# Two-stream transformer stack of four layers, then two multi-branch layers

A Trainium2 kernel in Tile, and a series of changes to it. Each change is traced through the code, then its result is given.

The 256 rows are processed as two streams of 128 rows; `stream(0)` and `stream(1)` are generators that yield the index of the weight unit they need next, and the final loop keeps stream 1 `LAG` = 4 positions behind stream 0. `ensure` loads units in index order on the sync queue into `raw` (3 slots) and splits each into a high part `H` and a low part `L` (7 slots each), which the streams' matmuls read. Every `gemm` accumulates split products in a PSUM `mm` tile, while transposes, scores and attention products use `w` tiles; each stream has two slots of either tag. Attention stages are put in a queue per stream and emitted from `tick` between the units of later products. Slots and semaphores are assigned by the scheduler from tile accesses, and the single-slot tags `gg` and `gb` carry in turn the memory rows, the norm gains and some mask tables.

## The inputs

The reference program's inputs, by name, type and shape:

~~~text
x: float32 [1, 256, 1024]
mem: float32 [1, 256, 1024]
positions: int32 [1, 256]
mem_ln_g: float32 [1024]
mem_ln_b: float32 [1024]
w_in_a: float32 [2, 1024, 3144]
idx_kn_g: float32 [2, 64]
idx_kn_b: float32 [2, 64]
w_in_b: float32 [1, 1024, 2560]
w_in_c: float32 [1, 1024, 2560]
w_mem_kv: float32 [4, 1024, 512]
w_out: float32 [4, 1024, 1024]
ln1_g: float32 [4, 1024]
ln1_b: float32 [4, 1024]
w_gate_up: float32 [4, 1024, 5632]
w_down: float32 [4, 2816, 1024]
ln2_g: float32 [4, 1024]
ln2_b: float32 [4, 1024]
p_2: float32 [2, 1, 256, 256]
positions_2: int32 [1, 256]
rel_bias_2: float32 [32, 12]
norm_pre_2: float32 [2, 1024]
norm_post_2: float32 [2, 1024]
w_in_2: float32 [2, 1024, 7328]
da_lambda_2: float32 [2, 4, 64]
da_subln_2: float32 [2, 128]
mla_q_norm_2: float32 [2, 256]
mla_w_qb_2: float32 [2, 256, 768]
mla_kv_norm_2: float32 [2, 128]
mla_w_kvb_2: float32 [2, 128, 1024]
sw_sinks_2: float32 [2, 8]
w_br_a_2: float32 [2, 512, 1024]
w_br_b_2: float32 [2, 512, 1024]
w_br_c_2: float32 [2, 512, 1024]
w_out_2: float32 [2, 1024, 1024]
w_ple_gate_2: float32 [2, 1024, 1024]
w_ple_proj_2: float32 [2, 256, 1024]
~~~

## The kernel

This version passes the check below. Parts that the changes do not touch are left out, as marked.

~~~python
import heapq
import math
from contextlib import ExitStack
import numpy as np
import concourse.bass as bass
import concourse.tile as tile
from concourse import mybir
from concourse._compat import with_exitstack
F32 = mybir.dt.float32
F32R = mybir.dt.float32r
I32 = mybir.dt.int32
AF = mybir.ActivationFunctionType
ALU = mybir.AluOpType
AX = mybir.AxisListType
P = 128
DEPTH = 4
DEPTH_2 = 2
D = 1024
DFF = 2816
ALPHA = (2 * DEPTH) ** 0.25
LN_EPS = 1e-5
RMS_EPS = 1e-6
BIG = 1e30
QSCALE = -0.125
MLA_QSCALE = -(96.0 ** -0.5)
IDX_SCALE = (8 * 64) ** -0.5
TWO_PI = 2.0 * math.pi
LAG = 4
QI_WAIT = 2
IDX_WAIT = 1
QK_WAIT = 1
AHEAD = 0
RAW_BUFS = 3
HL_BUFS = 7
C_IDENT = 0
C_INV = 128
C_MASK = C_INV + 24
C_DIL = C_MASK + 256
C_W = C_DIL + 3 * 256
def lam_init(l):
    return 0.8 - 0.6 * math.exp(-0.3 * l)
class Unit:
    def __init__(self, chunk, kt0, nkt, seq):
        self.chunk, self.kt0, self.nkt, self.seq = chunk, kt0, nkt, seq
class Chunk:
    def __init__(self, w, segs):
        self.w, self.segs = w, segs
        self.n = sum(b - a for a, b in segs)
        self.nk = w.shape[0] // P
        self.units = []
@with_exitstack
def tile_two_blocks(
    ctx: ExitStack, tc: tile.TileContext,
    x, mem, positions, mem_ln_g, mem_ln_b, w_in_a, idx_kn_g, idx_kn_b, w_in_b, w_in_c, w_mem_kv,
    w_out, ln1_g, ln1_b, w_gate_up, w_down, ln2_g, ln2_b, p_2, positions_2, rel_bias_2,
    norm_pre_2, norm_post_2, w_in_2, da_lambda_2, da_subln_2, mla_q_norm_2, mla_w_qb_2,
    mla_kv_norm_2, mla_w_kvb_2, sw_sinks_2, w_br_a_2, w_br_b_2, w_br_c_2, w_out_2, w_ple_gate_2,
    w_ple_proj_2, const, onehot, out,
):
    nc = tc.nc
    PSUM = bass.MemoryType.PSUM
    cp = ctx.enter_context(tc.tile_pool(name="cp", bufs=1))
    rp = ctx.enter_context(tc.tile_pool(name="rp", bufs=RAW_BUFS))
    hp = ctx.enter_context(tc.tile_pool(name="hp", bufs=HL_BUFS))
    xp = ctx.enter_context(tc.tile_pool(name="xp", bufs=1))
    bp = ctx.enter_context(tc.tile_pool(name="bp", bufs=1))
    wp = ctx.enter_context(tc.tile_pool(name="wp", bufs=3))
    sp = ctx.enter_context(tc.tile_pool(name="sp", bufs=2))
    ps = ctx.enter_context(tc.tile_pool(name="ps", bufs=2, space=PSUM))
    dp = ctx.enter_context(tc.tile_pool(name="dp", bufs=1, space=bass.MemoryType.DRAM))
    vec, act, pool, pe = nc.vector, nc.scalar, nc.gpsimd, nc.tensor
    cur = [0]
    def small(n, name, bufs=None):
        return sp.tile([P, n], F32, tag=f"{name}{cur[0]}", name=name, bufs=bufs)
    def work_tile(shape, name, bufs):
        return wp.tile(shape, F32, tag=f"{name}{cur[0]}", name=name, bufs=bufs)
    def psum(shape, name):
        return ps.tile(shape, F32, tag=f"{name}{cur[0]}", name=name)
    def bcast_row(ap2d, n):
        return bass.AP(tensor=ap2d.tensor, offset=ap2d.offset, ap=[[0, P], [1, n]])
    xt = [xp.tile([P, D], F32, tag=f"x{t}", name=f"x{t}") for t in range(2)]
    cst = cp.tile([P, C_DIL], F32, name="cst")
    posi = cp.tile([P, 2, 2], I32, name="posi")
    act.dma_start(cst[:, :C_MASK], const[:, :C_MASK])
    for half in range(2):
        s = slice(half * 512, half * 512 + 512)
        nc.sync.dma_start(xt[0][:, s], x[0, 0:P, s])
    for j, v in enumerate((positions, positions_2)):
        act.dma_start(posi[:, j, :], v[0, :].rearrange("(t p) -> p t", p=P))
    act.dma_start(xt[1], x[0, P : 2 * P, :])
    act.dma_start(cst[:, C_MASK:], const[:, C_MASK:C_DIL])
    causal = cst[:, C_MASK : C_MASK + 256]
    ident = cst[:, C_IDENT : C_IDENT + P]
    inv = cst[:, C_INV : C_INV + 24]
    neg_half = cp.tile([P, 8], F32, name="neg_half")
    vec.memset(neg_half, -0.5)
    NV = 40
    cols = cp.tile([P, NV], F32, name="cols")
    C_MG, C_MB, C_NP, C_QN, C_KN, C_SUB = 0, 8, 16, 32, 36, 38
    knb = cp.tile([P, 2, 2, 64], F32, name="knb")
    nsink = cp.tile([P, DEPTH_2, 8], F32, name="nsink")
    psink = cp.tile([P, DEPTH_2, 8], F32, name="psink")
    nlam = cp.tile([P, DEPTH_2], F32, name="nlam")
    rope_c, rope_s = [], []
    def prepare_columns():
        rows = cp.tile([NV, P], F32, name="rows")
        vecs = [(mem_ln_g, 8), (mem_ln_b, 8), (norm_pre_2, 16), (mla_q_norm_2, 4), (mla_kv_norm_2, 2), (da_subln_2, 2)]
        r0 = 0
        for v, n in vecs:
            flat = bass.AP(tensor=v.tensor, offset=v.offset, ap=[[P, n], [1, P]])
            act.dma_start(rows[r0 : r0 + n, :], flat)
            r0 += n
        ptr = psum([P, 512], "w")
        pe.transpose(ptr[:, :NV], rows, ident[:NV, :NV])
        vec.tensor_copy(cols, ptr[:, :NV])
        for l in range(DEPTH_2):
            vec.tensor_scalar(cols[:, C_SUB + l : C_SUB + l + 1], cols[:, C_SUB + l : C_SUB + l + 1],
                              0.5 * (1.0 - lam_init(l)), None, op0=ALU.mult)
    def prepare_index_norm():
        for j, v in enumerate((idx_kn_g, idx_kn_b)):
            act.dma_start(knb[:, j].rearrange("p a d -> p (a d)"), bcast_row(v, 2 * 64))
    def prepare_block2():
# ... lines 123 to 127 left out
        for l in range(DEPTH_2):
            dl = work_tile([P, 4, 64], "sm", 2)
            pool.dma_start(dl.rearrange("p a b -> p (a b)"), bcast_row(da_lambda_2[l, 0:1, :], 256))
            e2 = small(2, "lam_e")
            for j in range(2):
                prod = work_tile([P, 64], "rope1", 1)
                vec.scalar_tensor_tensor(out=prod, in0=dl[:, 2 * j], scalar=1.0, in1=dl[:, 2 * j + 1],
                                         op0=ALU.mult, op1=ALU.mult, accum_out=e2[:, j : j + 1])
            act.activation(e2, e2, AF.Exp)
            vec.tensor_tensor(out=nlam[:, l : l + 1], in0=e2[:, 1:2], in1=e2[:, 0:1], op=ALU.subtract)
            vec.tensor_scalar(nlam[:, l : l + 1], nlam[:, l : l + 1], -lam_init(l), None, op0=ALU.add)
    def prepare_rope():
        posf = cp.tile([P, 2, 2], F32, name="posf")
        pool.tensor_copy(posf, posi)
        ang = cp.tile([P, 2, 24], F32, name="ang")
        for t in range(2):
            pool.tensor_scalar(ang[:, t, 0:8], inv[:, 0:8], posf[:, 0, t : t + 1], None, op0=ALU.mult)
            pool.tensor_scalar(ang[:, t, 8:24], inv[:, 8:24], posf[:, 1, t : t + 1], None, op0=ALU.mult)
        angf = ang.rearrange("p t c -> p (t c)")
        kk = cp.tile([P, 48], F32, name="kk")
        kc = cp.tile([P, 48], F32, name="kc")
        MAGIC = 1.5 * 2.0 ** 23
        pool.tensor_scalar(kk, angf, 1.0 / TWO_PI, None, op0=ALU.mult)
        pool.tensor_scalar(kk, kk, MAGIC, None, op0=ALU.add)
        pool.tensor_scalar(kk, kk, MAGIC, None, op0=ALU.subtract)
        c1 = 6.28125
        c2 = float(np.float32(np.round((TWO_PI - c1) * 2.0 ** 21) / 2.0 ** 21))
        c3 = float(np.float32(TWO_PI - c1 - c2))
        for c in (c1, c2, c3):
            pool.tensor_scalar(kc, kk, c, None, op0=ALU.mult)
            pool.tensor_tensor(out=angf, in0=angf, in1=kc, op=ALU.subtract)
        trig = cp.tile([P, 2, 2, 24], F32, name="trig")
        tr_c, tr_s = trig[:, 0].rearrange("p t c -> p (t c)"), trig[:, 1].rearrange("p t c -> p (t c)")
        pool.tensor_scalar(tr_c, angf, math.pi / 2, None, op0=ALU.add)
        pool.tensor_scalar(kk, tr_c, math.pi, -TWO_PI, op0=ALU.is_gt, op1=ALU.mult)
        pool.tensor_tensor(out=tr_c, in0=tr_c, in1=kk, op=ALU.add)
        pool.tensor_copy(tr_s, angf)
        LIM = 3.1415925
        trf = trig.rearrange("p a t c -> p (a t c)")
        pool.tensor_scalar(trf, trf, LIM, -LIM, op0=ALU.min, op1=ALU.max)
        act.activation(trf, trf, AF.Sin)
        for lo, half in ((0, 8), (8, 16)):
            cc, ss = [], []
            for t in range(2):
                c = cp.tile([P, 2, half], F32, name=f"rc{half}_{t}")
                s = cp.tile([P, 2, half], F32, name=f"rs{half}_{t}")
                pool.tensor_copy(c[:, 0], trig[:, 0, t, lo : lo + half])
                pool.tensor_copy(c[:, 1], trig[:, 0, t, lo : lo + half])
                pool.tensor_scalar(s[:, 0], trig[:, 1, t, lo : lo + half], -1.0, None, op0=ALU.mult)
                pool.tensor_copy(s[:, 1], trig[:, 1, t, lo : lo + half])
                cc.append(c.rearrange("p a h -> p (a h)"))
                ss.append(s.rearrange("p a h -> p (a h)"))
            rope_c.append(cc)
            rope_s.append(ss)
    def rope(t, v, which, eng=pool):
        nh = v.shape[1]
        half = (8, 16)[which]
        c, s = rope_c[which][t], rope_s[which][t]
        bc = lambda a: a.unsqueeze(1).to_broadcast([P, nh, a.shape[1]])
        t1 = work_tile([P, nh, 2 * half], "rope1", 1)
        t2 = work_tile([P, nh, 2 * half], "rope2", 1)
        eng.tensor_tensor(out=t1, in0=v, in1=bc(c), op=ALU.mult)
        eng.tensor_tensor(out=t2[:, :, :half], in0=v[:, :, half:], in1=bc(s[:, :half]), op=ALU.mult)
        eng.tensor_tensor(out=t2[:, :, half:], in0=v[:, :, :half], in1=bc(s[:, half:]), op=ALU.mult)
        eng.tensor_tensor(out=v, in0=t1, in1=t2, op=ALU.add)
    units = []
    seq = [0]
    def add_units(ck, groups, step=2, at=None):
        made = []
        for g0, gn in groups:
            for k0 in range(g0, g0 + gn, step):
                made.append(len(units))
                units.append(Unit(ck, k0, min(step, g0 + gn - k0), seq[0] if at is None else at))
                seq[0] += at is None
        return made
    def chunk(w, *segs):
        ck = Chunk(w, segs)
        ck.units = add_units(ck, [(0, ck.nk)])
        return ck
    def mem_chunk(i, which, at):
        ck = Chunk(w_mem_kv[i], [(256 * which, 256 * which + 256)])
        ck.units = add_units(ck, [(0, 8)], 4, at)
        return ck
    def out_chunks(w, late):
        cks = [Chunk(w, [(0, 512)]), Chunk(w, [(512, 1024)])]
        early = [g for g in ((0, 4), (6, 2)) if g[0] != late] if late == 4 else [(0, 2), (6, 2)]
        order = [add_units(ck, early) for ck in cks]
        rest = [(4, 2)] if late == 4 else [(2, 4)]
        return cks, order, [add_units(ck, rest) for ck in cks]
    plan1, plan2 = [], []
    for i in range(DEPTH):
# ... lines 219 to 230 left out
            pl["qk"] = [chunk(w, *[(o + 256 * g + 128 * s, o + 256 * g + 128 * s + 128) for g in range(3)])
                        for s in range(2) for o in (0, 768)]
        else:
            pl["qk"] = []
            for g in range(3):
                pl["qk"].append(chunk(w, (256 * g, 256 * g + 256), (768 + 256 * g, 1024 + 256 * g)))
                if i == 0 and g == 0:
                    pl["mem"] = [mem_chunk(0, k, seq[0]) for k in range(2)]
        pl["out"] = out_chunks(w_out[i], 2 if kind == 1 else 4)
        pl["ff"] = []
        edge = seq[0]
        if i + 1 < DEPTH:
            pl["mem_next"] = [mem_chunk(i + 1, 0, edge)]
        for c in range(0, DFF, 512):
            e = min(c + 512, DFF)
            gate = chunk(w_gate_up[i], (c, e))
            if i + 1 < DEPTH and c == 0:
                pl["mem_next"].append(mem_chunk(i + 1, 1, edge))
            pl["ff"].append((c, gate, chunk(w_gate_up[i], (DFF + c, DFF + e))))
        pl["down"] = [chunk(w_down[i], (0, 512)), chunk(w_down[i], (512, 1024))]
        plan1.append(pl)
    for l in range(DEPTH_2):
        pl = {}
        w = w_in_2[l]
        pl["b"] = chunk(w, (2048, 2464))
        pl["aq"] = chunk(w, (0, 512))
        pl["ak"] = chunk(w, (512, 1024))
        pl["qb"] = [chunk(mla_w_qb_2[l], (c, c + 384)) for c in (0, 384)]
        pl["kvb"] = [chunk(mla_w_kvb_2[l], (c, c + 512)) for c in (0, 512)]
        pl["av"] = chunk(w, (1024, 1536))
        pl["ckv"] = chunk(w, (3488, 3744))
        pl["cq"] = chunk(w, (2976, 3488))
        pl["zb"] = chunk(w, (2464, 2976))
        pl["za"] = chunk(w, (1536, 2048))
        pl["zc"] = chunk(w, (3744, 4256))
        pl["br"] = []
        for b, wb in ((1, w_br_b_2), (0, w_br_a_2), (2, w_br_c_2)):
            g0 = 4256 + b * 1024
            gs = [chunk(w, (g0 + c, g0 + c + 512)) for c in (0, 512)]
            bs = [chunk(wb[l], (c, c + 512)) for c in (0, 512)]
            pl["br"].append((b, gs, bs))
        pl["pp"] = [chunk(w_ple_proj_2[l], (c, c + 512)) for c in (0, 512)]
        pl["out"] = [chunk(w_out_2[l], (c, c + 512)) for c in (0, 512)]
        pl["gate"] = [chunk(w_ple_gate_2[l], (c, c + 512)) for c in (0, 512)]
        plan2.append(pl)
    splits = {}
    state = {"next": 0}
    def ensure(n):
        while state["next"] <= min(n, len(units) - 1):
            u = units[state["next"]]
            ck = u.chunk
            raw = rp.tile([P, u.nkt, ck.n], F32, tag="raw", name="raw")
            o = 0
            for a, b in ck.segs:
                nc.sync.dma_start(
                    raw[:, :, o : o + b - a],
                    ck.w[u.kt0 * P : (u.kt0 + u.nkt) * P, a:b].rearrange("(k p) n -> p k n", p=P),
                )
                o += b - a
            h = hp.tile([P, u.nkt, ck.n], F32R, tag="H", name="H")
            lo = hp.tile([P, u.nkt, ck.n], F32R, tag="L", name="L")
            act.copy(h, raw)
            vec.tensor_tensor(out=lo, in0=raw, in1=h.bitcast(F32), op=ALU.subtract)
            splits[state["next"]] = (h, lo)
            state["next"] += 1
    queues = [[], []]
    now = [0, 0]
    started = [0, 0]
    count = [0]
    def defer(t, fn, after=1, at=None):
        count[0] += 1
        heapq.heappush(queues[t], (now[t] + after if at is None else at, count[0], fn))
    def job(t, *stages, span=1):
        at = max(now[t] + 1, started[t] + 1)
        started[t] = at + span - 1
        for k, fn in enumerate(stages):
            defer(t, fn, at=at + k)
        return at + len(stages)
    def tick(t):
        now[t] += 1
        run_until(t, now[t])
    def run_until(t, at):
        q = queues[t]
        while q and q[0][0] <= at:
            heapq.heappop(q)[2]()
    def finish(t, at):
        while queues[t] and queues[t][0][0] <= at:
            heapq.heappop(queues[t])[2]()
    def gemm_part(t, acc, ids, xh, xl, first, last):
        ck = units[ids[0]].chunk
        a = acc[:, : ck.n]
        for i in ids:
# ... lines 323 to 332 left out
            tick(t)
    def gemm(t, ck, xh, xl):
        acc = psum([P, 512], "mm")
        yield from gemm_part(t, acc, ck.units, xh, xl, True, True)
        return acc
    evac_n = [0]
    def evac(dst, src, scale=None):
        evac_n[0] += 1
        if scale is not None or evac_n[0] % 2:
            act.activation(dst, src, AF.Copy, scale=1.0 if scale is None else scale)
        else:
            vec.tensor_copy(dst, src)
    def transposes(src, n, width=P):
        tr = psum([P, 4, P], "w")
        for j in range(n):
            pe.transpose(tr[:width, j, :], src(j), ident)
        return tr
    def split_from(tr, n, h, lo, scale=None, cols_at=None):
        if cols_at is not None:
            for j in range(n):
                g = cols[:, cols_at + j : cols_at + j + 1]
                act.activation(h[:, j, :], tr[:, j, :], AF.Copy, scale=g)
                vec.scalar_tensor_tensor(out=lo[:, j, :], in0=tr[:, j, :], scalar=g, in1=h[:, j, :].bitcast(F32),
                                         op0=ALU.mult, op1=ALU.subtract)
        elif scale is not None:
            act.activation(h, tr[:, :n, :], AF.Copy, scale=scale)
            vec.scalar_tensor_tensor(out=lo, in0=tr[:, :n, :], scalar=scale, in1=h.bitcast(F32),
                                     op0=ALU.mult, op1=ALU.subtract)
        else:
            act.copy(h, tr[:, :n, :])
            vec.tensor_tensor(out=lo, in0=tr[:, :n, :], in1=h.bitcast(F32), op=ALU.subtract)
    def new_xT(t):
        return (xp.tile([P, 8, P], F32R, tag=f"xH{t}", name=f"xH{t}"),
                xp.tile([P, 8, P], F32R, tag=f"xL{t}", name=f"xL{t}"))
    def power(n, src, scale, eps):
        v = small(8, "pw_in")
        if scale is None:
            pool.tensor_scalar(v[:, :n], src, eps, None, op0=ALU.add)
        else:
            pool.tensor_scalar(v[:, :n], src, scale, eps, op0=ALU.mult, op1=ALU.add)
        r = small(8, "pw_out")
        pool.tensor_tensor(out=r[:, :n], in0=v[:, :n], in1=neg_half[:, :n], op=ALU.pow)
        return r[:, :n]
    def mean_rstd(st, eps):
        mv = small(2, "mv")
        vec.bn_aggr(mv, st)
        return mv, power(1, mv[:, 1:2], None, eps)
    gains = {}
    def load_gain(key, g, b):
        if key in gains:
            return gains[key]
        gt = xp.tile([P, D], F32, tag="gg", name="gg")
        pool.dma_start(gt, bcast_row(g, D))
        bt = None
        if b is not None:
            bt = xp.tile([P, D], F32, tag="gb", name="gb")
# ... lines 389 to 391 left out
    def add_norm(t, half, acc, st):
        xh = xt[t][:, half * 512 : half * 512 + 512]
        vec.scalar_tensor_tensor(out=xh, in0=xh, scalar=ALPHA, in1=acc, op0=ALU.mult, op1=ALU.add)
        vec.bn_stats(st[:, 6 * half : 6 * half + 6], xh)
    def finish_norm(t, st, gt, bt, feeds=True):
        mv, rstd = mean_rstd(st, LN_EPS)
        xT = new_xT(t) if feeds else None
        halves = [slice(0, 512), slice(512, 1024)]
        for half, s in enumerate(halves):
            vec.scalar_tensor_tensor(out=xt[t][:, s], in0=xt[t][:, s], scalar=mv[:, 0:1], in1=gt[:, s],
                                     op0=ALU.subtract, op1=ALU.mult)
            vec.scalar_tensor_tensor(out=xt[t][:, s], in0=xt[t][:, s], scalar=rstd, in1=bt[:, s],
                                     op0=ALU.mult, op1=ALU.add)
            if feeds:
                part_T(xt[t], xT, 4 * half, 4)
        return xT
    def scores(t, *sides):
        made = [psum([P, 2, 256], "w") for _ in sides]
        for j in range(len(sides[0][0])):
            for n in range(len(sides[0][1][j])):
                for s, (qs, kss) in zip(made, sides):
                    k = kss[j][n]
                    pe.matmul(s[:, j, n * P : n * P + k.shape[1]], qs[j], k, start=True, stop=True)
        return made
    def softmax_of(t, s, n, nk, biases, sums, inits=None, mins=None):
        sm = work_tile([P, 2, nk], "sm", 2)
        mn = mins if mins is not None else small(2, "mn", bufs=4)
        if biases is None:
            vec.tensor_reduce(mn, s[:, :n, :nk], axis=AX.X, op=ALU.min)
        for j in range(n):
            src = s[:, j, :nk]
            if biases is not None:
                vec.tensor_tensor_reduce(out=sm[:, j, :], in0=src, in1=biases[j], scale=1.0,
                                         scalar=3.0e38 if inits is None else inits[j],
                                         op0=ALU.add, op1=ALU.min, accum_out=mn[:, j : j + 1])
                src = sm[:, j, :]
            act.activation(sm[:, j, :], src, AF.Exp, bias=mn[:, j : j + 1], scale=-1.0,
                           accum_out=sums[:, j : j + 1])
        return sm
    def p_T(sm, n, nk):
        nkt = nk // P
        tr = psum([P, 4, P], "w")
        for j in range(n):
            for kt in range(nkt):
                pe.transpose(tr[:, j * nkt + kt, :], sm[:, j, kt * P : (kt + 1) * P], ident)
        pt = work_tile([P, 4, P], "PT", 2)
        evac(pt[:, : n * nkt, :], tr[:, : n * nkt, :])
        return pt
    def pv(pt, n, nk, vs):
        nkt = nk // P
        dv = vs[0][0].shape[1]
        o = psum([P, 512], "w")
        for j in range(n):
            for kt in range(nkt):
                pe.matmul(o[:, j * dv : (j + 1) * dv], pt[:, j * nkt + kt, :], vs[j][kt],
                          start=(kt == 0), stop=(kt == nkt - 1))
        return o[:, : n * dv]
    def normalise(dst, o, sums, n, w):
        r = small(8, "rinv")
        vec.reciprocal(r[:, :n], sums[:, :n])
        vec.tensor_tensor(out=dst, in0=o.rearrange("p (h w) -> p h w", w=w),
                          in1=r[:, :n].unsqueeze(2).to_broadcast([P, n, w]), op=ALU.mult)
    memT = [xp.tile([P, 4, 2 * P], F32R, tag=f"m{k}", name=f"memT{k}") for k in range(4)]
    mem_rows = []
    def load_mem():
        for m in range(2):
            mx = xp.tile([P, D], F32, tag=("gg", "gb")[m], name="memx")
            act.dma_start(mx, mem[0, m * P : (m + 1) * P, :])
            mem_rows.append(mx)
    def norm_mem(m):
        mx = mem_rows[m]
        st = small(12, "st")
        for half in range(2):
            vec.bn_stats(st[:, 6 * half : 6 * half + 6], mx[:, half * 512 : half * 512 + 512])
        mv, rstd = mean_rstd(st, LN_EPS)
        vec.tensor_scalar(mx, mx, mv[:, 0:1], rstd, op0=ALU.subtract, op1=ALU.mult)
    def mem_T(m, g):
        mx = mem_rows[m]
        tr = transposes(lambda j: mx[:, (4 * g + j) * P : (4 * g + j + 1) * P], 4)
        nat = work_tile([P, 4, P], "nat", 2)
        for j in range(4):
            kt = 4 * g + j
            act.activation(nat[:, j, :], tr[:, j, :], AF.Identity, scale=cols[:, C_MG + kt : C_MG + kt + 1],
                           bias=cols[:, C_MB + kt : C_MB + kt + 1])
        h = memT[g][:, :, m * P : (m + 1) * P]
        act.copy(h, nat)
        vec.tensor_tensor(out=memT[2 + g][:, :, m * P : (m + 1) * P], in0=nat, in1=h.bitcast(F32), op=ALU.subtract)
    mem_kv = {}
    def mem_gemm(t, layer, which, ck):
        if layer not in mem_kv:
            mem_kv[layer] = xp.tile([P, 2, 2, 256], F32, tag=f"m{4 + layer % 2}", name="mkv")
        acc = psum([P, 2, 256], "mm")
        for i in ck.units:
            yield i
            h, lo = splits[i]
            u = units[i]
            for j in range(u.nkt):
                kt = u.kt0 + j
                mh, ml = memT[kt // 4][:, kt % 4, :], memT[2 + kt // 4][:, kt % 4, :]
                for b in range(2):
                    c = slice(b * P, (b + 1) * P)
                    st, en = kt == 0 and b == 0, kt == 7 and b == 1
                    if which == 0:
                        ops = ((h[:, j, c], mh), (h[:, j, c], ml), (lo[:, j, c], mh))
                    else:
                        ops = ((mh[:, c], h[:, j]), (mh[:, c], lo[:, j]), (ml[:, c], h[:, j]))
                    for n, (lhs, rhs) in enumerate(ops):
                        pe.matmul(acc[:, b, :], lhs, rhs, start=st and n == 0, stop=en and n == 2,
                                  skip_group_check=True)
            tick(t)
        evac(mem_kv[layer][:, which], acc)
    bias_rep = dp.tile([12, P, 384], F32, tag="bias_rep", name="bias_rep")
    def prepare_bias():
        tab = cp.tile([33, 12], F32, name="tab")
        vec.memset(tab[32:33, :], BIG)
        pool.dma_start(tab[0:32, :], rel_bias_2)
        bias_v = dp.tile([12, 384], F32, tag="bias_v", name="bias_v")
        for a, b, w in ((0, 4, 0), (4, 12, 1)):
            oh = work_tile([33, 384], "sm", 2)
            pool.dma_start(oh, onehot[:, w * 384 : w * 384 + 384])
            pb = psum([P, 512], "w")
            pe.matmul(pb[: b - a, :384], tab[:, a:b], oh, start=True, stop=True)
            sb = work_tile([P, 384], "sm", 2)
            act.copy(sb[: b - a, :], pb[: b - a, :384])
            pool.dma_start(bias_v[a:b, :], sb[: b - a, :])
        pool.dma_start(
            bias_rep,
            bass.AP(tensor=bias_v.tensor, offset=bias_v.offset, ap=[[384, 12], [0, P], [1, 384]]),
        )
    def load_bias(t, h0):
# ... lines 522 to 524 left out
        else:
            if "bias" not in shared:
                shared["bias"] = xp.tile([P, 2, 2, w], F32, tag="gb", name="bias1")
# ... lines 528 to 537 left out
    def by_parity(a, g, e, w=64):
        return a[:, g * w : (g + 4) * w].rearrange("p (a b d) -> p a b d", a=2, b=2)[:, :, e, :]
    def nat_tile(n):
        return work_tile([P, n], "nat", 2)
    def q_evac(acc, n):
        nat = nat_tile(n)
        act.copy(nat, acc[:, :n])
        return nat
    def blocks_of(nat):
        return lambda j: nat[:, j * P : (j + 1) * P]
    def defer_T(t, src, n, *dsts, after=1):
        def go():
            tr = transposes(src, n)
            for dst, lo, hi, scale in dsts:
                evac(dst, tr[:, lo:hi, :], scale)
        defer(t, go, after)
    def part_T(src, xT, k0, n, scale=None, cols_at=None):
        tr = transposes(blocks_of(src[:, k0 * P :]), n)
        split_from(tr, n, xT[0][:, k0 : k0 + n, :], xT[1][:, k0 : k0 + n, :], scale, cols_at)
# ... lines 557 to 559 left out
        def a():
            made = scores(t, *[(d["q"], d["k"]) for d in sides])
            for x, d, s in zip(st, sides, made):
                x["sums"] = d["sums"] if "sums" in d else small(2, "sums", bufs=4)
                bias = d.get("bias")
                x["sm"] = softmax_of(t, s, n, nk, bias() if callable(bias) else bias, x["sums"],
                                     inits=d.get("inits"), mins=d.get("mins"))
        def b():
            for x in st:
                x["pt"] = p_T(x["sm"], n, nk)
        def c(i):
            sides[i]["done"](pv(st[i]["pt"], n, nk, sides[i]["v"]), st[i]["sums"])
        return job(t, a, b, *[lambda i=i: c(i) for i in range(len(sides))], span=len(sides))
    def block1(t):
# ... lines 574 to 579 left out
        for i in range(DEPTH):
            kind, j = i % 3, i // 3
            pl = plan1[i]
            b1 = bp.tile([P, DFF], F32, tag=f"bA{t}", name=f"b1_{t}")
            b2 = bp.tile([P, DFF], F32, tag=f"bB{t}", name=f"b2_{t}")
# ... lines 585 to 594 left out
            if kind == 1 and t == 0:
                shared["dil"] = xp.tile([P, 3, 256], F32, tag="gb", name="dil")
# ... lines 597 to 622 left out
                def sides(grp):
                    out = []
                    for h, r, _ in heads:
                        bl = [(4 * g + h) // 2 for g in grp]
                        out.append(([qT[r, b, :] for b in bl], [[k[r, b, :] for k in kTs] for b in bl]))
                    return out
                def masked(d, s, j, g):
                    vec.tensor_tensor_reduce(
                        out=d["sm"][:, g], in0=s[:, j, :nk], in1=shared["dil"][:, g, moff:], scale=1.0,
                        scalar=3.0e38 if g == 0 else d["mn"][:, g - 1 : g],
                        op0=ALU.add, op1=ALU.min, accum_out=d["mn"][:, g : g + 1])
                def a0():
                    made = scores(t, *sides((0, 1)))
                    for (_, _, d), s in zip(heads, made):
                        d["sm"] = work_tile([P, 3, nk], "sm", 2)
                        d["mn"], d["sum"] = small(3, "mn3"), small(1, "rsum")
                        masked(d, s, 0, 0)
                        masked(d, s, 1, 1)
                def a1():
                    made = scores(t, *sides((2,)))
                    for (_, _, d), s in zip(heads, made):
                        masked(d, s, 0, 2)
                        sm = d["sm"]
                        act.activation(sm, sm, AF.Exp, bias=d["mn"][:, 2:3], scale=-1.0, accum_out=d["sum"])
                        vec.tensor_tensor(out=sm[:, 1], in0=sm[:, 1], in1=sm[:, 2], op=ALU.add)
                        vec.tensor_tensor(out=sm[:, 0], in0=sm[:, 0], in1=sm[:, 1], op=ALU.add)
                def b():
                    for d in st:
                        d["pt"] = p_T(d["sm"], 1, nk)
                def c():
                    for h, _, d in heads:
                        o = pv(d["pt"], 1, nk, [[w[:, h * 192 : h * 192 + 192] for w in vs]])
                        normalise(mix[:, h * 192 : h * 192 + 192].unsqueeze(1), o, d["sum"], 1, 192)
# ... lines 656 to 708 left out
                def idx_T(ki=ki, natm=natm):
                    tr = psum([P, 4, P], "w")
                    pe.transpose(tr[:, 0, :], ki.rearrange("p a d -> p (a d)"), ident)
                    for b in range(2):
                        pe.transpose(tr[:, 1 + b, :], natm[:, b * P : (b + 1) * P], ident)
                    vec.tensor_copy(kiT, tr[:, 0, :])
                    act.activation(qmT, tr[:, 1:3, :], AF.Copy, scale=QSCALE)
# ... lines 716 to 737 left out
            if i > 0:
                ends.append(mem_jobs())
            mk = dmask[:, :nk] if kind == 0 else mask0
            if kind == 1:
                for s in range(2):
                    for c, dst in enumerate((qT, kT)):
                        acc = yield from gemm(t, pl["qk"][2 * s + c], *xT)
                        nat = q_evac(acc, 384)
                        rope64(nat)
                        d = dst.rearrange("p (g s) c -> p g s c", s=2)[:, :, s, :]
                        defer_T(t, blocks_of(nat), 3, (d, 0, 3, QSCALE if c == 0 else None), after=QK_WAIT)
                    started[t] = max(started[t], now[t] + QK_WAIT)
                    ends.append(dilated_job(s))
            else:
                for g in range(3):
                    acc = yield from gemm(t, pl["qk"][g], *xT)
                    nat = q_evac(acc, 512)
                    rope64(nat)
                    defer_T(t, blocks_of(nat), 4, (qT[:, 2 * g : 2 * g + 2, :], 0, 2, QSCALE),
                            (kT[:, 2 * g : 2 * g + 2, :], 2, 4, None), after=QK_WAIT)
                    started[t] = max(started[t], now[t] + QK_WAIT)
                    ends.append(head_jobs(4 * g, mk))
                    if i == 0 and g == 0:
                        if t == 0:
                            for k in range(2):
                                yield from mem_gemm(t, 0, k, pl["mem"][k])
                        ends.append(mem_jobs())
            gt, bt = load_gain((i, 1), ln1_g[i : i + 1, :], ln1_b[i : i + 1, :])
            st = small(12, "st")
            cks, early, late = pl["out"]
            if kind == 1:
# ... lines 769 to 773 left out
            xT = new_xT(t)
            for k0, n in ek:
                part_T(mix, xT, k0, n)
            accs = [psum([P, 512], "mm") for _ in range(2)]
            defer(t, lambda: part_T(mix, xT, *lk), at=end)
            for half in range(2):
                yield from gemm_part(t, accs[half], early[half], *xT, True, False)
            run_until(t, end)
            for half in range(2):
                yield from gemm_part(t, accs[half], late[half], *xT, False, True)
                add_norm(t, half, accs[half], st)
            xT = finish_norm(t, st, gt, bt)
            if "mem_next" in pl:
                yield from mem_gemm(t, i + 1, t, pl["mem_next"][t])
            hH = bp.tile([P, 22, P], F32R, tag=f"bA{t}", name=f"hH{t}")
            hL = bp.tile([P, 22, P], F32R, tag=f"bB{t}", name=f"hL{t}")
            def h_T(a, k0, nb):
                tr = transposes(blocks_of(a), nb)
                split_from(tr, nb, hH[:, k0 : k0 + nb, :], hL[:, k0 : k0 + nb, :], scale=0.5)
            for c, cg, cu in pl["ff"]:
                acc = yield from gemm(t, cg, *xT)
                n = cg.n
                a = nat_tile(n)
                act.activation(a, acc[:, :n], AF.Tanh, scale=0.5)
                vec.scalar_tensor_tensor(out=a, in0=a, scalar=1.0, in1=acc[:, :n], op0=ALU.add, op1=ALU.mult)
                acc = yield from gemm(t, cu, *xT)
                vec.tensor_tensor(out=a, in0=a, in1=acc[:, :n], op=ALU.mult)
                defer(t, lambda a=a, c=c, n=n: h_T(a, c // P, n // P))
                if t == 0 and i == 0 and c == 512:
                    prepare_bias()
                if t == 0 and i == 0 and c == 1024:
                    prepare_block2()
            gt, bt = load_gain((i, 2), ln2_g[i : i + 1, :], ln2_b[i : i + 1, :])
            st = small(12, "st")
            for half in range(2):
                acc = yield from gemm(t, pl["down"][half], hH, hL)
                add_norm(t, half, acc, st)
            xT = finish_norm(t, st, gt, bt, i + 1 < DEPTH)
    def block2(t):
        nkt = t + 1
        nk = nkt * P
        moff = 0 if t else P
        v3 = lambda a, o, n: a[:, o : o + n * P].rearrange("p (b c) -> p b c", c=P)
        for l in range(DEPTH_2):
            pl = plan2[l]
            m1 = bp.tile([P, DFF], F32, tag=f"bA{t}", name=f"m1_{t}")
            m2 = bp.tile([P, DFF], F32, tag=f"bB{t}", name=f"m2_{t}")
# ... lines 821 to 823 left out
            shared["b", l, t] = (mkT, mv_, akT, av, ckT, cv)
            sh = [shared["b", l, n] for n in range(nkt)]
            sz_ba = xp.tile([P, 2, 512], F32, tag=f"m{t}", name=f"sz_ba{t}")
            sz_c = xp.tile([P, 2, 512], F32, tag=f"m{2 + t}", name=f"sz_c{t}")
# ... lines 828 to 830 left out
            for half in range(2):
                part_T(xt[t], xT, 4 * half, 4, cols_at=C_NP + 8 * l + 4 * half)
            ssq = small(2, "ssq")
            act.activation(m2[:, 0:1024], xt[t], AF.Square, accum_out=ssq[:, 0:1])
            rs = small(2, "rs")
            vec.tensor_copy(rs[:, 0:1], power(1, ssq[:, 0:1], 1.0 / D, RMS_EPS))
            vec.tensor_scalar(rs[:, 1:2], rs[:, 0:1], 0.5, None, op0=ALU.mult)
            rstd, half_rstd = rs[:, 0:1], rs[:, 1:2]
            def u_copy(dst, src):
                act.activation(dst, src, AF.Copy, scale=rstd)
            def u_evac(acc, n):
                nat = nat_tile(n)
                u_copy(nat, acc[:, :n])
                return nat
            def z_part(ck, dst):
                acc = yield from gemm(t, ck, *xT)
                act.activation(dst, acc, AF.Tanh, scale=half_rstd)
                vec.scalar_tensor_tensor(out=dst, in0=dst, scalar=1.0, in1=acc, op0=ALU.add, op1=ALU.mult)
            def z_gate(k, o):
                vec.scalar_tensor_tensor(out=sz[k], in0=sz[k], scalar=rstd, in1=o, op0=ALU.mult, op1=ALU.mult)
            acc = yield from gemm(t, pl["b"], *xT)
            bn = nat_tile(416)
            ssq = small(2, "ssq")
            act.activation(bn[:, 0:256], acc[:, 0:256], AF.Square, scale=rstd, accum_out=ssq[:, 0:1])
            act.activation(bn[:, 256:384], acc[:, 256:384], AF.Square, scale=rstd, accum_out=ssq[:, 1:2])
# ... lines 856 to 862 left out
            nT = xp.tile([P, 2, 3, P], F32R, tag=f"m{4 + t}", name="bnT")
            nT = (nT[:, 0], nT[:, 1])
            def b_T(bn=bn):
                tr = transposes(blocks_of(bn), 3)
                split_from(tr, 2, nT[0], nT[1], cols_at=C_QN + 2 * l)
                split_from(tr[:, 2:3, :], 1, nT[0][:, 2:3, :], nT[1][:, 2:3, :], cols_at=C_KN + l)
# ... lines 869 to 874 left out
            def head_T(nat, dst, scale):
                tr = transposes(lambda j: nat[:, j, :], 4, 96)
                evac(dst, tr[:96], scale)
# ... lines 878 to 921 left out
                def b():
                    st["pt"] = p_T(st[0], 2, nk)
                def c():
                    o = pv(st["pt"], 2, nk, [[s[3][:, (h0 + e) * P : (h0 + e + 1) * P] for s in sh] for e in range(2)])
                    for e in range(2):
                        act.activation(oa[:, (h0 + e) * P : (h0 + e + 1) * P], o[:, e * P : (e + 1) * P], AF.Square,
                                       accum_out=ssq4[:, h0 + e : h0 + e + 1])
                    vec.tensor_copy(oa[:, h0 * P : h0 * P + 2 * P], o)
# ... lines 930 to 944 left out
                def bias_of(e, g=g, box=bias_box):
                    if e == 0:
                        box["b"] = [load_bias(t, 4 + 4 * g + 2 * k) for k in range(2)]
                    return [b[:, e, :] for b in box["b"]]
# ... lines 949 to 960 left out
            def finish_a():
                rs4 = power(4, ssq4, 1.0 / P, RMS_EPS)
                z_gate(1, oa)
                sz3 = sz[1].rearrange("p (h w) -> p h w", w=P)
                pool.tensor_tensor(out=sz3, in0=sz3, in1=rs4.unsqueeze(2).to_broadcast([P, 4, P]), op=ALU.mult)
# ... lines 966 to 987 left out
            m3 = bp.tile([P, DFF], F32, tag=f"bA{t}", name=f"m3_{t}")
# ... lines 989 to 992 left out
            for n, (b, gs, bs) in enumerate(pl["br"]):
                bT = xp.tile([P, 8, P], F32R, tag=f"m{4 + t}", name=f"bT{t}")
                def br_T(n=n, b=b, bT=bT):
                    tr = transposes(blocks_of(sz[n]), 4)
                    if b == 0:
                        g = cols[:, C_SUB + l : C_SUB + l + 1]
                        act.activation(bT[:, 0:4, :], tr, AF.Copy, scale=g)
                        vec.scalar_tensor_tensor(out=bT[:, 4:8, :], in0=tr, scalar=g, in1=bT[:, 0:4, :].bitcast(F32),
                                                 op0=ALU.mult, op1=ALU.subtract)
                    else:
                        split_from(tr, 4, bT[:, 0:4, :], bT[:, 4:8, :], scale=0.5)
# ... lines 1004 to 1014 left out
            pT = xp.tile([P, 2, 2, P], F32R, tag=f"m{4 + t}", name="pT")
# ... lines 1016 to 1056 left out
    def stream(t):
        yield from block1(t)
        yield from block2(t)
    END = len(units)
    s0, s1 = stream(0), stream(1)
    def pos(i):
        if i is None:
            return 2 - LAG
        return units[i].seq if i < END else seq[0]
    want1 = None
    while True:
        cur[0] = 0
        i0 = next(s0, END)
        if i0 < END:
            ensure(i0 + AHEAD)
        cur[0] = 1
        while want1 != END and (i0 == END or pos(want1) <= pos(i0) - LAG):
            want1 = next(s1, END)
            if want1 < END:
                ensure(want1 + AHEAD)
        if i0 == END:
            break
_INS = ['x', 'mem', 'positions', 'mem_ln_g', 'mem_ln_b', 'w_in_a', 'idx_kn_g', 'idx_kn_b', 'w_in_b', 'w_in_c',
        'w_mem_kv', 'w_out', 'ln1_g', 'ln1_b', 'w_gate_up', 'w_down', 'ln2_g', 'ln2_b', 'p_2', 'positions_2',
        'rel_bias_2', 'norm_pre_2', 'norm_post_2', 'w_in_2', 'da_lambda_2', 'da_subln_2', 'mla_q_norm_2',
        'mla_w_qb_2', 'mla_kv_norm_2', 'mla_w_kvb_2', 'sw_sinks_2', 'w_br_a_2', 'w_br_b_2', 'w_br_c_2', 'w_out_2',
        'w_ple_gate_2', 'w_ple_proj_2']
def _constants():
# ... lines 1085 to 1087 left out
    for m in range(4):
        c[:, C_MASK + m * 256 : C_MASK + (m + 1) * 256] = np.where(ok[m], 0.0, BIG)
    c[:, C_IDENT : C_IDENT + P] = np.eye(P)
    f = np.float32
# ... lines 1092 to 1102 left out
            if valid[i]:
                oh[bucket[i], w, i] = -1.0
            else:
                oh[32, w, i] = 1.0
    return c, oh.reshape(33, 768)
def kernel(**inputs):
    import concourse.bacc as _bacc
    from concourse.bass_utils import run_bass_kernel_spmd as _run
    nc = _bacc.Bacc("TRN2", target_bir_lowering=False, num_devices=1)
    arrays, args = {}, []
    given = [(n, np.ascontiguousarray(inputs[n])) for n in _INS] + list(zip(("const", "onehot"), _constants()))
    for name, a in given:
        arrays[f"in_{name}_dram"] = a
        args.append(nc.dram_tensor(f"in_{name}_dram", a.shape, mybir.dt.from_np(a.dtype), kind="ExternalInput").ap())
    args.append(nc.dram_tensor("out_0_dram", (1, 256, D), F32, kind="ExternalOutput").ap())
    with tile.TileContext(nc) as tc:
        tile_two_blocks(tc, *args)
    r = _run(nc, [arrays], core_ids=[0])
    return r.results[0]["out_0_dram"]
~~~

## The check

Each version is built for the chip and then run in the instruction-level simulator with its race detector on. The run must end, and the outputs must be finite and agree with the reference within bounds. A version can fail by a data race (a PSUM bank conflict among them), a semaphore race, a deadlock, NaN or inf, wrong values, a read of memory that it has not written, or a refusal by the build. The simulator fills memory that was never written with NaN and refuses most reads of bytes that still belong to an earlier tile. Tile gives a tile its slot at its first write; tiles of one tag take their slots in the order in which the code first writes them, while other ready work may be reordered; a deadlock over slots is found when the kernel is built.

## Change 1, to the kernel above

~~~diff
--- before.py
+++ after.py
@@ -29,7 +29,7 @@
 QI_WAIT = 2
 IDX_WAIT = 1
 QK_WAIT = 1
-AHEAD = 0
+AHEAD = 4
 RAW_BUFS = 3
 HL_BUFS = 7
 C_IDENT = 0
@@ -243,10 +243,13 @@
             pl["mem_next"] = [mem_chunk(i + 1, 0, edge)]
         for c in range(0, DFF, 512):
             e = min(c + 512, DFF)
+            if e - c <= 256:
+                pl["ff"].append((c, e - c, chunk(w_gate_up[i], (c, e), (DFF + c, DFF + e)), None))
+                continue
             gate = chunk(w_gate_up[i], (c, e))
             if i + 1 < DEPTH and c == 0:
                 pl["mem_next"].append(mem_chunk(i + 1, 1, edge))
-            pl["ff"].append((c, gate, chunk(w_gate_up[i], (DFF + c, DFF + e))))
+            pl["ff"].append((c, e - c, gate, chunk(w_gate_up[i], (DFF + c, DFF + e))))
         pl["down"] = [chunk(w_down[i], (0, 512)), chunk(w_down[i], (512, 1024))]
         plan1.append(pl)
     for l in range(DEPTH_2):
@@ -790,14 +793,17 @@
             def h_T(a, k0, nb):
                 tr = transposes(blocks_of(a), nb)
                 split_from(tr, nb, hH[:, k0 : k0 + nb, :], hL[:, k0 : k0 + nb, :], scale=0.5)
-            for c, cg, cu in pl["ff"]:
+            for c, n, cg, cu in pl["ff"]:
                 acc = yield from gemm(t, cg, *xT)
-                n = cg.n
                 a = nat_tile(n)
                 act.activation(a, acc[:, :n], AF.Tanh, scale=0.5)
                 vec.scalar_tensor_tensor(out=a, in0=a, scalar=1.0, in1=acc[:, :n], op0=ALU.add, op1=ALU.mult)
-                acc = yield from gemm(t, cu, *xT)
-                vec.tensor_tensor(out=a, in0=a, in1=acc[:, :n], op=ALU.mult)
+                if cu is None:
+                    up = acc[:, n : 2 * n]
+                else:
+                    acc = yield from gemm(t, cu, *xT)
+                    up = acc[:, :n]
+                vec.tensor_tensor(out=a, in0=a, in1=up, op=ALU.mult)
                 defer(t, lambda a=a, c=c, n=n: h_T(a, c // P, n // P))
                 if t == 0 and i == 0 and c == 512:
                     prepare_bias()
@@ -1115,7 +1121,7 @@
         arrays[f"in_{name}_dram"] = a
         args.append(nc.dram_tensor(f"in_{name}_dram", a.shape, mybir.dt.from_np(a.dtype), kind="ExternalInput").ap())
     args.append(nc.dram_tensor("out_0_dram", (1, 256, D), F32, kind="ExternalOutput").ap())
-    with tile.TileContext(nc) as tc:
+    with tile.TileContext(nc, linearize=True) as tc:
         tile_two_blocks(tc, *args)
     r = _run(nc, [arrays], core_ids=[0])
     return r.results[0]["out_0_dram"]
~~~

The change sets `AHEAD` to 4, computes each layer's last 256 gate and up columns from one chunk, and builds with `linearize=True`. Two things are to be checked: whether `acc` holds gate in its first `n` columns and up in the next `n`, and whether the units between the two streams' positions, with those fetched ahead, fit the `HL_BUFS` slots of `H` and `L` in program order.

The merged chunk has the segments `(c, e)` and `(DFF + c, DFF + e)` with c = 2560 and e = 2816. `ensure` writes them to `raw[:, :, o : o + b - a]` in list order, gate at o = 0 and up at o = 256, and `ck.n` is 512. With n = 256, `acc[:, :n]` is gate and `acc[:, n : 2 * n]` is up, so this place holds.

Stream 0's request for unit 0 makes `ensure(i0 + AHEAD)` write units 0 to 4; its requests for 1 and 2 add units 5 and 6. That is seven `H` tiles in seven slots. Stream 1 starts at this point and stops at its own request for unit 0.

Stream 0's request for unit 3 then needs an eighth slot, for unit 7. Unit 0 comes free after stream 1's matmuls on it, which are emitted once stream 0 requests unit 4. `linearize=True` puts them behind `act.copy(h, raw)`, which waits for them: the circle is closed. `L` counts alike but is written after `h`. A second circle, `dil` against a gain tile in the one `gb` slot, stands later, in layer 1.

Verdict: it deadlocks.

Result: the version deadlocked.

~~~text
DeadlockException: Deadlock detected!
Tile H_204 (needed by I-206, InstTensorCopy from kernel.py::295) is waiting for a slot of tag 'H' (without tag= or offset=, a tile's tag is its name) of pool 'hp' (bufs=7); all of that tag's slots are held by H_125, H_131, H_137, H_143, H_149, H_161, H_173.
If the tiles on a line above must be live at the same time, raise bufs= for their tag or give some of them another tag.
  line 1124, in kernel: with tile.TileContext(nc, linearize=True) as tc:
~~~

## Change 2, to the kernel above

~~~diff
--- before.py
+++ after.py
@@ -32,6 +32,7 @@
 AHEAD = 0
 RAW_BUFS = 3
 HL_BUFS = 7
+WARM = 3
 C_IDENT = 0
 C_INV = 128
 C_MASK = C_INV + 24
@@ -86,14 +87,22 @@
         s = slice(half * 512, half * 512 + 512)
         nc.sync.dma_start(xt[0][:, s], x[0, 0:P, s])
     for j, v in enumerate((positions, positions_2)):
-        act.dma_start(posi[:, j, :], v[0, :].rearrange("(t p) -> p t", p=P))
-    act.dma_start(xt[1], x[0, P : 2 * P, :])
-    act.dma_start(cst[:, C_MASK:], const[:, C_MASK:C_DIL])
+        pool.dma_start(posi[:, j, :], v[0, :].rearrange("(t p) -> p t", p=P))
+    def load_second_rows():
+        nc.sync.dma_start(xt[1], x[0, P : 2 * P, :])
+        pool.dma_start(cst[:, C_MASK:], const[:, C_MASK:C_DIL])
     causal = cst[:, C_MASK : C_MASK + 256]
     ident = cst[:, C_IDENT : C_IDENT + P]
     inv = cst[:, C_INV : C_INV + 24]
     neg_half = cp.tile([P, 8], F32, name="neg_half")
     vec.memset(neg_half, -0.5)
+    idle = hp.tile([P, 256], F32, tag="L", name="idle")
+    vec.memset(idle, 0.0)
+    warm = psum([P, 512], "mm")
+    def keep_busy(n):
+        for _ in range(n):
+            tc.keep_in_program_order(pe.matmul(warm[:, :256], idle[:, :P], idle, start=True, stop=True))
+    keep_busy(WARM)
     NV = 40
     cols = cp.tile([P, NV], F32, name="cols")
     C_MG, C_MB, C_NP, C_QN, C_KN, C_SUB = 0, 8, 16, 32, 36, 38
@@ -243,10 +252,13 @@
             pl["mem_next"] = [mem_chunk(i + 1, 0, edge)]
         for c in range(0, DFF, 512):
             e = min(c + 512, DFF)
+            if e - c <= 256:
+                pl["ff"].append((c, e - c, chunk(w_gate_up[i], (c, e), (DFF + c, DFF + e)), None))
+                continue
             gate = chunk(w_gate_up[i], (c, e))
             if i + 1 < DEPTH and c == 0:
                 pl["mem_next"].append(mem_chunk(i + 1, 1, edge))
-            pl["ff"].append((c, gate, chunk(w_gate_up[i], (DFF + c, DFF + e))))
+            pl["ff"].append((c, e - c, gate, chunk(w_gate_up[i], (DFF + c, DFF + e))))
         pl["down"] = [chunk(w_down[i], (0, 512)), chunk(w_down[i], (512, 1024))]
         plan1.append(pl)
     for l in range(DEPTH_2):
@@ -790,14 +802,17 @@
             def h_T(a, k0, nb):
                 tr = transposes(blocks_of(a), nb)
                 split_from(tr, nb, hH[:, k0 : k0 + nb, :], hL[:, k0 : k0 + nb, :], scale=0.5)
-            for c, cg, cu in pl["ff"]:
+            for c, n, cg, cu in pl["ff"]:
                 acc = yield from gemm(t, cg, *xT)
-                n = cg.n
                 a = nat_tile(n)
                 act.activation(a, acc[:, :n], AF.Tanh, scale=0.5)
                 vec.scalar_tensor_tensor(out=a, in0=a, scalar=1.0, in1=acc[:, :n], op0=ALU.add, op1=ALU.mult)
-                acc = yield from gemm(t, cu, *xT)
-                vec.tensor_tensor(out=a, in0=a, in1=acc[:, :n], op=ALU.mult)
+                if cu is None:
+                    up = acc[:, n : 2 * n]
+                else:
+                    acc = yield from gemm(t, cu, *xT)
+                    up = acc[:, :n]
+                vec.tensor_tensor(out=a, in0=a, in1=up, op=ALU.mult)
                 defer(t, lambda a=a, c=c, n=n: h_T(a, c // P, n // P))
                 if t == 0 and i == 0 and c == 512:
                     prepare_bias()
@@ -1115,7 +1130,7 @@
         arrays[f"in_{name}_dram"] = a
         args.append(nc.dram_tensor(f"in_{name}_dram", a.shape, mybir.dt.from_np(a.dtype), kind="ExternalInput").ap())
     args.append(nc.dram_tensor("out_0_dram", (1, 256, D), F32, kind="ExternalOutput").ap())
-    with tile.TileContext(nc) as tc:
+    with tile.TileContext(nc, linearize=True) as tc:
         tile_two_blocks(tc, *args)
     r = _run(nc, [arrays], core_ids=[0])
     return r.results[0]["out_0_dram"]
~~~

The change adds warm-up matmuls on `idle` and `warm`, moves early loads, puts two into `load_second_rows`, joins the last gate and up columns, and sets `linearize=True`. Two things are to be checked: whether `xt[1]` and the mask columns of `cst` are written before their first read, and whether the `L` slot of `idle` and the `mm0` slot of `warm` come free for later tiles.

`load_second_rows` is new and occurs once, in its `def`, so no untouched line calls it: `xt[1]` and columns 152 to 407 of `cst` are never loaded. That would put NaN into stream 1 in the simulator, but a circular wait over slots is found earlier, when the kernel is built.

`keep_busy(WARM)` emits three matmuls, which wait for the `memset` of `idle`. After the third, one of seven `L` slots and one of two `mm0` slots come free, so that place holds.

The circle lies at `gb`, which has one slot. It holds `bt` of key `(0, 2)`, and `gains` gives both streams that same tile. When stream 0 requests the last `down` unit U, stream 1 stops at U-3, four units short of its `finish_norm`, which reads `bt[:, s]`. Stream 0 goes on to layer 1, where `kind == 1 and t == 0` makes `dil` under tag `gb` and loads it. The load waits for the release of `bt`, the release for stream 1's `finish_norm`, and `linearize=True` keeps that behind the load.

Verdict: it deadlocks.

Result: the version deadlocked.

~~~text
DeadlockException: Deadlock detected!
Tile dil_3402 (needed by I-3403, InstDMACopy from kernel.py::609) is waiting for a slot of tag 'gb' of pool 'xp' (bufs=1); all of that tag's slots are held by gb_2943.
If the tiles on a line above must be live at the same time, raise bufs= for their tag or give some of them another tag.
  line 1133, in kernel: with tile.TileContext(nc, linearize=True) as tc:
~~~

## Change 3, to the kernel above

~~~diff
--- before.py
+++ after.py
@@ -29,7 +29,7 @@
 QI_WAIT = 2
 IDX_WAIT = 1
 QK_WAIT = 1
-AHEAD = 0
+AHEAD = 1
 RAW_BUFS = 3
 HL_BUFS = 7
 C_IDENT = 0
@@ -243,10 +243,13 @@
             pl["mem_next"] = [mem_chunk(i + 1, 0, edge)]
         for c in range(0, DFF, 512):
             e = min(c + 512, DFF)
+            if e - c <= 256:
+                pl["ff"].append((c, e - c, chunk(w_gate_up[i], (c, e), (DFF + c, DFF + e)), None))
+                continue
             gate = chunk(w_gate_up[i], (c, e))
             if i + 1 < DEPTH and c == 0:
                 pl["mem_next"].append(mem_chunk(i + 1, 1, edge))
-            pl["ff"].append((c, gate, chunk(w_gate_up[i], (DFF + c, DFF + e))))
+            pl["ff"].append((c, e - c, gate, chunk(w_gate_up[i], (DFF + c, DFF + e))))
         pl["down"] = [chunk(w_down[i], (0, 512)), chunk(w_down[i], (512, 1024))]
         plan1.append(pl)
     for l in range(DEPTH_2):
@@ -790,14 +793,17 @@
             def h_T(a, k0, nb):
                 tr = transposes(blocks_of(a), nb)
                 split_from(tr, nb, hH[:, k0 : k0 + nb, :], hL[:, k0 : k0 + nb, :], scale=0.5)
-            for c, cg, cu in pl["ff"]:
+            for c, n, cg, cu in pl["ff"]:
                 acc = yield from gemm(t, cg, *xT)
-                n = cg.n
                 a = nat_tile(n)
                 act.activation(a, acc[:, :n], AF.Tanh, scale=0.5)
                 vec.scalar_tensor_tensor(out=a, in0=a, scalar=1.0, in1=acc[:, :n], op0=ALU.add, op1=ALU.mult)
-                acc = yield from gemm(t, cu, *xT)
-                vec.tensor_tensor(out=a, in0=a, in1=acc[:, :n], op=ALU.mult)
+                if cu is None:
+                    up = acc[:, n : 2 * n]
+                else:
+                    acc = yield from gemm(t, cu, *xT)
+                    up = acc[:, :n]
+                vec.tensor_tensor(out=a, in0=a, in1=up, op=ALU.mult)
                 defer(t, lambda a=a, c=c, n=n: h_T(a, c // P, n // P))
                 if t == 0 and i == 0 and c == 512:
                     prepare_bias()
@@ -1115,7 +1121,7 @@
         arrays[f"in_{name}_dram"] = a
         args.append(nc.dram_tensor(f"in_{name}_dram", a.shape, mybir.dt.from_np(a.dtype), kind="ExternalInput").ap())
     args.append(nc.dram_tensor("out_0_dram", (1, 256, D), F32, kind="ExternalOutput").ap())
-    with tile.TileContext(nc) as tc:
+    with tile.TileContext(nc, linearize=True) as tc:
         tile_two_blocks(tc, *args)
     r = _run(nc, [arrays], core_ids=[0])
     return r.results[0]["out_0_dram"]
~~~

The change sets `AHEAD` to 1, merges the final 256-column gate and up chunks into one two-segment chunk, and builds with `linearize=True`. Two things are to be checked: whether each `H` and `L` tile that `ensure` writes one unit early finds a slot freed earlier in program order, and whether the merged chunk's segments land in `acc` in the order in which the feed-forward loop reads them.

`add_units` numbers units as it is called. In layer 0 let m be the first unit of `mem_chunk(i + 1, 0, edge)`: that chunk is m and m+1, the first gate m+2 to m+5, `mem_chunk(i + 1, 1, edge)` m+6 and m+7, the first up m+8 onward. Stream 0 reads `pl["mem_next"][0]`, stream 1 `pl["mem_next"][1]`, and both read gate and up.

When stream 0 requests m+5, at position `edge` + 3, stream 1 consumes m-1 and stops at m+6; `ensure(want1 + AHEAD)` writes m+7. `H` holds m+2 to m+7. Stream 0 next requests m+8, and `ensure` writes m+8 into the seventh slot and then needs an eighth for m+9. Stream 1 has yet to read all seven tiles, and its matmuls are emitted after this `ensure`. `linearize=True` keeps them behind `act.copy(h, raw)`: the copy waits for a slot, the slot for matmuls, the matmuls for the copy.

The segments hold: gate fills columns 0 to 255 of `acc` and up 256 to 511. A second circle, `dil` against a gain tile in the one `gb` slot, stands later, in layer 1.

Verdict: it deadlocks.

Result: the version deadlocked.

~~~text
DeadlockException: Deadlock detected!
Tile H_2003 (needed by I-2005, InstTensorCopy from kernel.py::295) is waiting for a slot of tag 'H' (without tag= or offset=, a tile's tag is its name) of pool 'hp' (bufs=7); all of that tag's slots are held by H_1851, H_1885, H_1897, H_1920, H_1940, H_1981, H_1997.
If the tiles on a line above must be live at the same time, raise bufs= for their tag or give some of them another tag.
  line 1124, in kernel: with tile.TileContext(nc, linearize=True) as tc:
~~~

## Change 4, to the kernel above

~~~diff
--- before.py
+++ after.py
@@ -243,10 +243,13 @@
             pl["mem_next"] = [mem_chunk(i + 1, 0, edge)]
         for c in range(0, DFF, 512):
             e = min(c + 512, DFF)
+            if e - c <= 256:
+                pl["ff"].append((c, e - c, chunk(w_gate_up[i], (c, e), (DFF + c, DFF + e)), None))
+                continue
             gate = chunk(w_gate_up[i], (c, e))
             if i + 1 < DEPTH and c == 0:
                 pl["mem_next"].append(mem_chunk(i + 1, 1, edge))
-            pl["ff"].append((c, gate, chunk(w_gate_up[i], (DFF + c, DFF + e))))
+            pl["ff"].append((c, e - c, gate, chunk(w_gate_up[i], (DFF + c, DFF + e))))
         pl["down"] = [chunk(w_down[i], (0, 512)), chunk(w_down[i], (512, 1024))]
         plan1.append(pl)
     for l in range(DEPTH_2):
@@ -790,14 +793,17 @@
             def h_T(a, k0, nb):
                 tr = transposes(blocks_of(a), nb)
                 split_from(tr, nb, hH[:, k0 : k0 + nb, :], hL[:, k0 : k0 + nb, :], scale=0.5)
-            for c, cg, cu in pl["ff"]:
+            for c, n, cg, cu in pl["ff"]:
                 acc = yield from gemm(t, cg, *xT)
-                n = cg.n
                 a = nat_tile(n)
                 act.activation(a, acc[:, :n], AF.Tanh, scale=0.5)
                 vec.scalar_tensor_tensor(out=a, in0=a, scalar=1.0, in1=acc[:, :n], op0=ALU.add, op1=ALU.mult)
-                acc = yield from gemm(t, cu, *xT)
-                vec.tensor_tensor(out=a, in0=a, in1=acc[:, :n], op=ALU.mult)
+                if cu is None:
+                    up = acc[:, n : 2 * n]
+                else:
+                    acc = yield from gemm(t, cu, *xT)
+                    up = acc[:, :n]
+                vec.tensor_tensor(out=a, in0=a, in1=up, op=ALU.mult)
                 defer(t, lambda a=a, c=c, n=n: h_T(a, c // P, n // P))
                 if t == 0 and i == 0 and c == 512:
                     prepare_bias()
~~~

The change loads each layer's last 256 gate columns and 256 up columns as one 512-wide chunk and takes both products from a single `gemm`. Two things are to be checked: whether `acc[:, :n]` and `acc[:, n : 2 * n]` hold matching gate and up columns, and whether both streams, with fewer units per layer, still get their `raw`, `H`, `L` and `mm` slots without a circular wait.

The joined branch runs for c = 2560, e = 2816, where e - c is 256. `ensure` copies the segments in list order: gate columns 2560 to 2815 go to offsets 0 to 255 of each `raw` row, up columns DFF+2560 to DFF+2815 to offsets 256 to 511. The product therefore has gate j in column j and up j in column 256 + j. With n = 256, `acc[:, :n]` and `acc[:, n : 2 * n]` match, and `h_T(a, 20, 2)` fills the last two of 22 blocks.

The joined chunk has four units of `[P, 2, 512]`, numbered consecutively before `down` and read by both streams in that order. At stream 0's request i0, stream 1 stands at i0-4, so units i0-4 to i0 occupy five of seven `H` and `L` slots. Each `raw` is released by its own split, the copy and the subtraction that follow its load.

`acc` is 512 fp32 wide, one 2 KiB bank. It stays live until the `tensor_tensor` on `up`; the first `down` accumulator takes the stream's other `mm` slot. Each of these slots is released by earlier work. The first entry of `pl["ff"]`, where two memory units bring `H` to seven of seven, is unchanged.

Verdict: it passes the check.

Result: the version passed the check.

## Change 5, to the kernel above

~~~diff
--- before.py
+++ after.py
@@ -456,13 +456,14 @@
     def load_mem():
         for m in range(2):
             mx = xp.tile([P, D], F32, tag=("gg", "gb")[m], name="memx")
-            act.dma_start(mx, mem[0, m * P : (m + 1) * P, :])
+            tc.keep_in_program_order(pool.dma_start(mx, mem[0, m * P : (m + 1) * P, :]))
             mem_rows.append(mx)
     def norm_mem(m):
         mx = mem_rows[m]
         st = small(12, "st")
         for half in range(2):
-            vec.bn_stats(st[:, 6 * half : 6 * half + 6], mx[:, half * 512 : half * 512 + 512])
+            tc.keep_in_program_order(
+                vec.bn_stats(st[:, 6 * half : 6 * half + 6], mx[:, half * 512 : half * 512 + 512]))
         mv, rstd = mean_rstd(st, LN_EPS)
         vec.tensor_scalar(mx, mx, mv[:, 0:1], rstd, op0=ALU.subtract, op1=ALU.mult)
     def mem_T(m, g):
~~~

The change issues the `memx` loads from the `pool` queue instead of `act`, and passes these loads and the `bn_stats` calls of `norm_mem` to `tc.keep_in_program_order`. Two things are to be checked: whether each pinned load can take its `gg` or `gb` slot without waiting for an instruction pinned behind it, and whether each pinned `bn_stats` still waits for the load of its `mx`.

`memx` takes `gg` for m = 0 and `gb` for m = 1, each a tag with one slot. Layer 0's `mem_gemm(t, 0, k, pl["mem"][k])` reads `memT`, which `mem_T` writes from `mem_rows`, so both loads are emitted before it. The other takers that the printed lines show follow: `load_gain((i, 1), ...)` stands after the loop over g that contains this `mem_gemm`, `load_gain((i, 2), ...)` after that, `dil` belongs to layer 1, and `bias1` to the second block. Each pinned load finds its slot empty and waits for no tile's release, hence for nothing pinned behind it.

`norm_mem` reads `mx = mem_rows[m]`, so its two `bn_stats` stand behind the load of that tile in the code. The scheduler keeps each tile's access history and gives the reads a wait on the load's completion, whichever queue issues the DMA. Pinning orders load and read each behind earlier code, the direction of the data, so by itself it adds no circle.

The pinned reads also write `st`. `sp` has `bufs=2`, and each call reads its `st` in `mean_rstd` before it ends, so a wait for a slot of `st` is a wait for earlier code.

Verdict: it passes the check.

Result: the version passed the check.

## Change 6, to the kernel above

~~~diff
--- before.py
+++ after.py
@@ -140,15 +140,14 @@
         posf = cp.tile([P, 2, 2], F32, name="posf")
         pool.tensor_copy(posf, posi)
         ang = cp.tile([P, 2, 24], F32, name="ang")
-        for t in range(2):
-            pool.tensor_scalar(ang[:, t, 0:8], inv[:, 0:8], posf[:, 0, t : t + 1], None, op0=ALU.mult)
-            pool.tensor_scalar(ang[:, t, 8:24], inv[:, 8:24], posf[:, 1, t : t + 1], None, op0=ALU.mult)
+        for j, lo, hi in ((0, 0, 8), (1, 8, 24)):
+            pool.tensor_tensor(out=ang[:, :, lo:hi], in0=inv[:, lo:hi].unsqueeze(1).to_broadcast([P, 2, hi - lo]),
+                               in1=posf[:, j].unsqueeze(2).to_broadcast([P, 2, hi - lo]), op=ALU.mult)
         angf = ang.rearrange("p t c -> p (t c)")
         kk = cp.tile([P, 48], F32, name="kk")
         kc = cp.tile([P, 48], F32, name="kc")
         MAGIC = 1.5 * 2.0 ** 23
-        pool.tensor_scalar(kk, angf, 1.0 / TWO_PI, None, op0=ALU.mult)
-        pool.tensor_scalar(kk, kk, MAGIC, None, op0=ALU.add)
+        pool.tensor_scalar(kk, angf, 1.0 / TWO_PI, MAGIC, op0=ALU.mult, op1=ALU.add)
         pool.tensor_scalar(kk, kk, MAGIC, None, op0=ALU.subtract)
         c1 = 6.28125
         c2 = float(np.float32(np.round((TWO_PI - c1) * 2.0 ** 21) / 2.0 ** 21))
~~~

The change computes `ang` with two broadcast `tensor_tensor` products in place of four `tensor_scalar` products, and fuses the scaling of `kk` with the addition of `MAGIC`. Two things are to be checked: whether each `ang[:, t, c]` gets `inv[:, c]` times the position that `posf` holds for its block and row tile, and whether the fused `kk` still rounds to the integer the range reduction needs.

`posi[:, j, :]` holds the positions of block j with the row tile t last, and `posf` copies that layout. In the new product, `inv[:, lo:hi].unsqueeze(1)` repeats along t and `posf[:, j].unsqueeze(2)` repeats along the column. Element (t, c) is therefore `inv[:, c]` times `posf[:, j, t]`. The tuples give j = 0 for columns 0 to 7 and j = 1 for 8 to 23, so all 24 columns of both row tiles are written once with the right position. Broadcast inputs of both forms already feed `pool.tensor_tensor`, in `rope` and in `finish_a`.

`MAGIC` is 1.5 · 2^23, so for a quotient smaller than 2^22, which the unfused form needed too, the sum lies between 2^23 and 2^24, where fp32 values are 1 apart. Whether the product is rounded before the addition or not, the stored sum is an integer, and the separate subtraction of `MAGIC` gives it back exactly.

The two ways can differ only when the quotient lies next to a half integer. The reduced angle is then near +π or near -π, which differ by one full turn; `trf` is clamped to ±`LIM`, and the sine agrees within rounding. `tr_c`, the angle plus π/2, is taken back by a full turn where it exceeds π, so the cosine agrees too.

Verdict: it passes the check.

Result: the version passed the check.

## Change 7, on top of change 4

~~~diff
--- before.py
+++ after.py
@@ -243,9 +243,6 @@
             pl["mem_next"] = [mem_chunk(i + 1, 0, edge)]
         for c in range(0, DFF, 512):
             e = min(c + 512, DFF)
-            if e - c <= 256:
-                pl["ff"].append((c, e - c, chunk(w_gate_up[i], (c, e), (DFF + c, DFF + e)), None))
-                continue
             gate = chunk(w_gate_up[i], (c, e))
             if i + 1 < DEPTH and c == 0:
                 pl["mem_next"].append(mem_chunk(i + 1, 1, edge))
~~~

The change removes the branch that joined the last 256 gate and up columns, so every slice of the feed-forward layer gets separate gate and up chunks again. Two things are to be checked: whether each `pl["ff"]` entry gives the loop an `n` equal to the width of `cg` and `cu`, and whether the units are numbered in the order in which `gemm` consumes them.

Every pass of the loop now appends `(c, e - c, gate, chunk(w_gate_up[i], (DFF + c, DFF + e)))`. For c = 0 to 2048 the width e - c is 512; for c = 2560 it is 256. Both chunks of an entry are e - c wide, so `n` equals `cg.n` and the width of `cu`. `cu` is always a chunk, so the loop takes the `else`, runs the second `gemm` and reads `acc[:, :n]`; gate was already moved into `a`. `h_T(a, 20, 2)` ends at block 22 of 22.

`chunk` numbers its units when called, gate's four and then up's four, and the loop consumes gate and then up, with `down` following. `ensure` fetches in the same order, so H and L usually hold units i0-4 to i0, five of seven.

The tightest spot is the first entry, where `mem_chunk(i + 1, 1, edge)` puts two units between gate and up. At stream 0's first up unit, `H` holds four gate, two memory and one up unit: seven in seven slots. Stream 1 then consumes both memory units and one gate unit before stream 0 asks again.

Verdict: it passes the check.

Result: the version passed the check.
